# A change to a kernel

A Trainium2 kernel in raw Bass. Each change is traced through the code before it is run; then its result is given, and at the end why.

## The inputs

From the reference program:

~~~python
D_MODEL = 1024
BATCH = 1
SEQ = 256
DEPTH = 2
N_A_LAYERS = DEPTH // 2
N_B_LAYERS = DEPTH - N_A_LAYERS
CONV_WIDTH = 3
D_FF = ((8 * D_MODEL // 3 + 127) // 128) * 128
HEAD_DIM = 128
N_HEADS = D_MODEL // HEAD_DIM
BLOCK_SIZE = 256
TOP_K_BLOCKS = 3
Q_CHUNK = 128
EPS = 1e-6
kernel_name = "yoco_shortconv_moba_convffn"
_drawn_inputs = setup_inputs
def setup_inputs(seed: int = 0) -> dict:
    key = jax.random.key(seed)
    ks = jax.random.split(key, 16)
    D, F = D_MODEL, D_FF
    def nrm(k, shape, fan_in):
        return jax.random.normal(k, shape, jnp.float32) * (fan_in ** -0.5)
    def gain(k, shape):
        return 1.0 + 0.05 * jax.random.normal(k, shape, jnp.float32)
    return {
        "x": jax.random.normal(ks[0], (BATCH, SEQ, D), jnp.float32),
        "norm_mix": gain(ks[1], (DEPTH, D)),
        "norm_ffn": gain(ks[2], (DEPTH, D)),
        "ffn_w_up": nrm(ks[3], (DEPTH, D, 2 * F), D),
        "ffn_conv": nrm(ks[4], (DEPTH, CONV_WIDTH, F), CONV_WIDTH),
        "ffn_conv_b": 0.01 * jax.random.normal(ks[5], (DEPTH, F), jnp.float32),
        "ffn_w_down": nrm(ks[6], (DEPTH, F, D), F),
        "a_w_in": nrm(ks[7], (N_A_LAYERS, D, 3 * D), D),
        "a_conv": nrm(ks[8], (N_A_LAYERS, CONV_WIDTH, D), CONV_WIDTH),
        "a_w_out": nrm(ks[9], (N_A_LAYERS, D, D), D),
        "kv_norm": gain(ks[10], (D,)),
        "w_kv": nrm(ks[11], (D, 2 * D), D),
        "b_w_q": nrm(ks[12], (N_B_LAYERS, D, D), D),
        "b_w_o": nrm(ks[13], (N_B_LAYERS, D, D), D),
        "final_norm": gain(ks[14], (D,)),
    }
def setup_inputs(seed=0):
    import zlib
    import numpy as np
    out = dict(_drawn_inputs(seed))
    spreads = {}
    factors = {'ffn_conv_b': 8.0, 'kv_norm': 3.929}
    for name, (base, spread) in spreads.items():
        noise = np.random.default_rng([zlib.crc32(name.encode()), seed]).standard_normal(out[name].shape)
        drawn = base * np.exp(spread * noise) if base else spread * noise
        out[name] = __import__('jax').numpy.asarray(drawn.astype(out[name].dtype))
    for name, factor in factors.items():
        out[name] = (out[name] * factor).astype(out[name].dtype)
    return out
~~~

## The kernel

This version passes the check below. Parts that the changes do not touch are left out, as marked.

~~~python
from contextlib import ExitStack
import concourse.bass as bass
from concourse import mybir
F32 = mybir.dt.float32
F32R = mybir.dt.float32r
ALU = mybir.AluOpType
ACT = mybir.ActivationFunctionType
AX_X = mybir.AxisListType.X
P = 128
EPS = 1e-6
# ... lines 11 to 23 stand in the diff
    SCALE = float(P) ** -0.5
    SLOPE = [2.0 ** (-8.0 * (h + 1) / NH) for h in range(NH)]
    assert S == 2 * P and D == 1024 and UNITS * 2 * P == F and COLS == 2 * D and UNITS % 4 == 3
    A_IN, A_B, A_OUT = 0, KD, KD + KD // 2
    FFN = [A_OUT + KD // 2, 0]
    V0 = FFN[0] + 3 * UNITS
    KQ0 = V0 + KD // 2
# ... lines 31 to 36 stand in the diff
    assert TURN % RAW == 0 and TURN % SPLIT == 0
    AHEAD = [FFN[0] + 1, V0 + 1, FFN[1] + 1]
# ... lines 39 to 61 left out
    assert place(V0 - 2) == place(V0 + 2) == place(V0 + 6) and place(V0 - 1) == place(V0 + 3) == place(V0 + 5)
    def gate_slot(l, j):
# ... lines 64 to 75 stand in the diff
        def sb(name, shape, dt=F32):
            return ctx.enter_context(nc.sbuf_tensor(name, shape, dt))
        def sem(name):
            return ctx.enter_context(nc.semaphore(name))
        raw = sb("raw", [P, RAW, COLS])
        wgt = sb("wgt", [P, 2, SPLIT + 1, COLS], F32R)
        xs = sb("xs", [P, 2, D])
        hA = sb("hA", [P, 2, KD, S], F32R)
# ... lines 84 to 86 left out
        v_lo = sb("v_lo", [P, 2, D], F32R)
        kq_hi = sb("kq_hi", [P, 2, 2, 512], F32R)
# ... lines 89 to 103 stand in the diff
        tail_ms = sb("tail_ms", [P, 1])
        rstd = sb("rstd", [P, 2])
        minus_half = sb("minus_half", [P, 1])
        mx = sb("mx", [P, 2, 2])
        nbias = sb("nbias", [P, 2, 2])
# ... lines 109 to 118 stand in the diff
        whole = scratch[:, 1024:2048].rearrange("p (b e n) -> p b e n", b=2, e=2)
        a_whole = gain[:].rearrange("p (b e n) -> p b e n", b=2, e=2)
        act_hi = kq_hi[:].rearrange("p a b n -> p (a b n)").rearrange("p (u e n) -> p u e n", u=4, e=2)
        act_lo = kq_lo[:].rearrange("p a b n -> p (a b n)").rearrange("p (u e n) -> p u e n", u=4, e=2)
        pair = [ctx.enter_context(nc.psum_tensor(f"pair{i}", [P, 2, 512], F32)) for i in range(2)]
        acc = [[ctx.enter_context(nc.psum_tensor(f"acc{t}{h}", [P, 512], F32)) for h in range(2)] for t in range(2)]
        by_rows = [pair[t][:, 0, :] for t in range(2)]
        tr = [pair[h][:, 1, :] for h in range(2)]
# ... lines 127 to 137 stand in the diff
        w_lo_ready = sem("w_lo_ready")
        ahead_hi = sem("ahead_hi")
        ahead_lo = sem("ahead_lo")
# ... lines 141 to 150 stand in the diff
        c_scaled = sem("c_scaled")
        x_new = sem("x_new")
        squared = sem("squared")
# ... lines 154 to 156 left out
        normed_ready = sem("normed_ready")
        x_T = sem("x_T")
        kv_scaled = sem("kv_scaled")
        late_normed = sem("late_normed")
        opening_copied = sem("opening_copied")
# ... lines 162 to 172 stand in the diff
        a_sum = sem("a_sum")
        cx_ready = sem("cx_ready")
# ... lines 175 to 210 left out
        tail_scaled = sem("tail_scaled")
# ... lines 212 to 230 stand in the diff
            return 2 * (l * (UNITS - 1) + j - 1) + b + 1
        def head_bank(h):
            return pair[0][:, h % 2, :] if h >= NH - 2 else acc[h // 2 % 2][h % 2][:]
# ... lines 234 to 309 stand in the diff
                sp.wait_ge(tail_scaled, h + 1)
                sp.dma_start(out_rows[:, 1, cols], normed[:, 1, cols]).then_inc(stored, 16)
            sp.wait_ge(stored, 80)
        @block.gpsimd
        def _(pool):
# ... lines 315 to 317 left out
            pool.memset(ident[:], 0.0).then_inc(zeroed, 1)
            pool.memset(minus_half[:], -0.5).then_inc(zeroed, 1)
# ... lines 320 to 326 stand in the diff
                root(0, t)
            pool.wait_ge(inv_all_ready, 1)
            for i in range(KD // 2):
                pool.wait_ge(a_sum, a_turn(i, 0))
# ... lines 331 to 346 left out
        def _(act):
            def hi(s, turn=None):
                act.wait_ge(landed[s % RAW], after(16 * (s // RAW + 1), turn, 16 * (TURN // RAW)))
                if s >= SPLIT:
                    act.wait_ge(slot_done, after(before(s) + 1, turn, TURN))
                act.activation(split_slot(s)[0], raw[:, s % RAW, :], ACT.Copy).then_inc(w_hi_ready, 2 if s + 1 in AHEAD else 1)
            def hi_ahead(o):
# ... lines 354 to 357 left out
                act.activation(split_slot(s)[0], raw[:, s % RAW, :], ACT.Copy).then_inc(ahead_hi, 1)
            def square(z, t, h):
                part = xs[:, t, 512 * h:512 * h + 512]
                if z:
# ... lines 362 to 388 stand in the diff
            def boundary(r, n):
# ... lines 390 to 471 left out
            def exp(h):
                e = h % 2
                act.wait_ge(nbias_ready, h + 1)
                for t, cols in ((0, slice(0, 128)), (1, slice(128, 384))):
                    act.activation(logits[:, e, cols], logits[:, e, cols], ACT.Exp, bias=nbias[:, e, t:t + 1],
                                   scale=SCALE, accum_out=psums[:, e, t:t + 1]).then_inc(exp_ready, 1)
            def kq_copy(i):
                act.wait_ge(slot_done, KQ0 + i + 1)
# ... lines 480 to 486 stand in the diff
                act.activation(kq_hi[:, i // 2 % 2, i % 2, :].rearrange("p (e n) -> p e n", e=2), whole[:, i % 2],
                               ACT.Copy).then_inc(kq_hi_ready, 1)
# ... lines 489 to 494 left out
            def first_quarter_hi(q):
                act.wait_ge(*((first_landed[q], 16) if q < 3 else (landed[0], 16)))
                part = slice(q * COLS // 4, (q + 1) * COLS // 4)
                act.activation(split_slot(0)[0][:, part], raw[:, 0, part],
                               ACT.Copy).then_inc(first_hi if q < 3 else w_hi_ready, 1)
            def second_half_hi(g):
                act.wait_ge(*((landed[1], 16) if g else (second_landed, 16)))
# ... lines 502 to 540 stand in the diff
                hi(2 * i + 3)
                mixer_cross(i, 1)
# ... lines 543 to 554 left out
            load_gain(1)
# ... lines 556 to 561 stand in the diff
            v(0, 0)
            hi(V0 + 3)
# ... lines 564 to 630 left out
        def _(dve):
            def lo(s, turn=None):
                dve.wait_ge(w_hi_ready, after(s + 1, turn, TURN))
                whi, wlo = split_slot(s)
                dve.tensor_tensor(wlo, raw[:, s % RAW, :], whi.bitcast(F32),
                                  ALU.subtract).then_inc(w_lo_ready, 2 if s + 1 in AHEAD else 1)
# ... lines 637 to 642 left out
            def lo_ahead(o):
                dve.wait_ge(ahead_hi, o + 1)
                whi, wlo = split_slot(AHEAD[o])
                dve.tensor_tensor(wlo, raw[:, AHEAD[o] % RAW, :], whi.bitcast(F32), ALU.subtract).then_inc(ahead_lo, 1)
            def residual(r, t, h):
                dve.wait_ge(*((slot_done, LAST[r] + 1) if t and h else (acc_done, 3 * r + 2 * t + h + 1)))
                part = xs[:, t, 512 * h:512 * h + 512]
                if r:
                    dve.tensor_tensor(part, part, acc[t][h][:], ALU.add).then_inc(x_new, 1)
                else:
                    dve.wait_ge(rstd_ready, t + 1)
# ... lines 654 to 662 stand in the diff
            def apply_gain(n, t, h):
                dve.wait_ge(gain_in, 16 * (GAINED.index(n) + 1))
                dve.wait_ge(x_new, step4(STAT[n] - 1, t, h))
                cols = slice(512 * h, 512 * h + 512)
                dve.tensor_tensor(normed[:, t, cols], xs[:, t, cols], gain[:, cols], ALU.mult).then_inc(gained, 1)
            def normalise(n, t):
                dve.wait_ge(rstd_ready, 2 * STAT[n] + t + 1)
                for h in range(2):
                    cols = slice(512 * h, 512 * h + 512)
                    if n == 2:
                        dve.wait_ge(x_new, step4(1, t, h))
                        dve.tensor_scalar(normed[:, t, cols], xs[:, t, cols], rstd[:, t:t + 1], None,
                                          ALU.mult).then_inc(normed_ready, 1)
                    else:
                        dve.wait_ge(gained, step4(GAINED.index(n), t, h))
                        dve.tensor_scalar(normed[:, t, cols], normed[:, t, cols], rstd[:, t:t + 1], None,
# ... lines 679 to 694 stand in the diff
                                      ALU.subtract).then_inc(h_lo_ready, 1)
# ... lines 696 to 779 left out
            def a_whole_sum(i, b):
                dve.wait_ge(a_cross, a_turn(i, b))
                dve.tensor_tensor(a_whole[:, b], a_whole[:, b], main[b], ALU.add).then_inc(a_sum, 1)
            c_all, cx = a_whole[:, 0], a_whole[:, 1]
            def conv_a(i):
                dve.wait_ge(a_sum, a_turn(i, 1))
                dve.wait_ge(c_scaled, i + 1)
                dve.tensor_tensor(cx, c_all, cx, ALU.mult).then_inc(cx_ready, 1)
# ... lines 788 to 794 stand in the diff
                                             in1=conv_out[:, f, 1:S], op0=ALU.mult, op1=ALU.add).then_inc(a_conv_op, 1)
                    dve.wait_ge(a_conv_op, 2 * f + 2)
                    dve.scalar_tensor_tensor(out=conv_out[:, f, 2:S], in0=cx[:, e, 0:S - 2], scalar=tap[0],
                                             in1=conv_out[:, f, 2:S], op0=ALU.mult, op1=ALU.add).then_inc(a_conv_done, 1)
# ... lines 799 to 831 left out
            def normal_probs(h):
# ... lines 833 to 835 left out
                dve.wait_ge(rinv_ready, h + 1)
# ... lines 837 to 854 stand in the diff
            def second_half_lo(g):
                dve.wait_ge(*((w_hi_ready, 2) if g else (second_hi, 1)))
# ... lines 857 to 892 stand in the diff
                lo(2 * i + 3)
                a_whole_sum(i, 1)
# ... lines 895 to 1003 left out
        def _(pe):
# ... lines 1005 to 1009 left out
            def wait_slot(s, turn=None):
                if s in AHEAD:
                    pe.wait_ge(ahead_lo, AHEAD.index(s) + 1)
                    return
                pe.wait_ge(w_lo_ready, after(s + 1, turn, TURN))
            def project(s, b, hid, halves):
# ... lines 1016 to 1027 left out
                    return last
                for turn_of, run in enumerate((narrow, both) if b else (both, narrow)):
# ... lines 1030 to 1041 stand in the diff
                    for k in ks:
                        w = slice(256 * k + P * e, 256 * k + P * e + P)
                        pe.matmul(pair[b][:, e, :].rearrange("p (a n) -> p a n", a=2), whi[:, w], hA[:, :, k, :],
                                  start=k == 0, stop=False)
            def part_narrow(s, b, ks):
                wlo = split_slot(s)[1]
                for e in range(2):
                    for k in ks:
                        w = slice(256 * k + P * e, 256 * k + P * e + P)
                        last = pe.matmul(pair[b][:, e, 0:S], wlo[:, w], hA[:, 0, k, :], start=False, stop=k == KD - 1)
                return last
            def rows_of_two(s, t, n=None, late=None):
# ... lines 1054 to 1056 left out
                for g in range(2):
                    for k in range(4 * g, 4 * g + 4):
                        w = slice(256 * k, 256 * k + 256)
# ... lines 1060 to 1072 stand in the diff
                ah, al = [part[:, P * t:P * t + P] for part in left[e]]
                wh, wl = [[w[:, D * e + 512 * h:D * e + 512 * h + 512] for h in range(2)] for w in split_slot(s)]
# ... lines 1075 to 1078 left out
                for h in range(2):
                    last = pe.matmul(acc[t][h][:], al, wh[h], start=False, stop=h == closes)
# ... lines 1081 to 1089 stand in the diff
                    last.then_inc(x_T, 1)
            def accumulate_half(s, left, t, h, closes=True):
                whi, wlo = split_slot(s)
# ... lines 1093 to 1177 left out
            def ffn(l, n):
                open_two(FFN[l], n)
                two_after_opening(gate_slot(l, 1), l)
                gate_up(l, 2)
                pe.wait_ge(squared, step4(2 * l + 1, 1, 1))
                down(l, 2)
                for j in range(3, UNITS):
                    gate_up(l, j)
                    down(l, j)
                j = UNITS - 2
                U = l * UNITS + j
                ends = (FFN[l] + 3 * UNITS - 2, act_pair(j), (act_lo_ready, U + 1), act_pair(j + 1), (act_lo_ready, U + 2))
                if l:
# ... lines 1191 to 1244 stand in the diff
            for k in range(KD // 2):
                pe.wait_ge(a_sum, a_turn(KD // 2 - 1 + k // 2, k % 2))
# ... lines 1247 to 1259 left out
            rows_of_two(V0 + 2, 1).then_inc(slot_done, 2)
            wait_slot(KQ0)
# ... lines 1262 to 1268 stand in the diff
                dst = head_bank(h)
# ... lines 1270 to 1322 left out
            out_rows_of(1, 0).then_inc(slot_done, 1)
            weigh(2 * p)
# ... lines 1325 to 1342 stand in the diff
~~~

## The check

Each version is built for the chip and then run in the instruction-level simulator with its race detector on. The run must end, and the outputs must be finite and agree with the reference within bounds. A version can fail by a data race, a semaphore race, a deadlock, NaN or inf, wrong values, a read of memory that it has not written, or a refusal by the build. The simulator fills memory that was never written with NaN and refuses most reads of bytes that still belong to an earlier tile. The race detector takes semaphore waits and drains, with what follows from them, as order. Queue order serves between TensorE's matmuls and transposes, except in the row-tile case below; on another engine it does not order a compute instruction's write after an earlier compute instruction's read, whatever the distance. It also counts as data races, when nothing orders them, two engines on one PSUM bank and 32-partition quadrant, reads included; two matmuls from different row tiles of one tiling mode into one bank and quadrant; and two Pool instructions in which different Q7 cores both read or both write the same 16 partitions, the cores being counted from each operand's start partition. A wait on an engine's compute instruction covers its earlier compute instructions. Most reads of SBUF or PSUM bytes last written under another tensor's name are refused, padding included.

## Change 1, to the kernel above

~~~diff
--- before.py
+++ after.py
@@ -11,13 +11,30 @@
 RAW = 6
 SPLIT = 3
 MASKED = -1e30
-def build(nc, x, norm_mix, norm_ffn, ffn_w_up, ffn_conv, ffn_conv_b, ffn_w_down,
-          a_w_in, a_conv, a_w_out, kv_norm, w_kv, b_w_q, b_w_o, final_norm, out):
+def slot_order(D, F):
+    units = F // 256
+    order = []
+    for i in range(D // 256):
+        order += [("a_w_in", 0, D + 256 * i, False), ("a_w_in", 0, 2 * D + 256 * i, False)]
+    order += [("a_w_in", 0, 256 * i, False) for i in range(D // 256)]
+    order += [("a_w_out", 0, 256 * i, True) for i in range(D // 256)]
+    def ffn(l):
+        pieces = []
+        for j in range(units):
+            pieces += [("ffn_w_up", l, 256 * j, False), ("ffn_w_up", l, F + 256 * j, False)]
+            if j >= 2:
+                pieces.append(("ffn_w_down", l, 256 * (j - 2), True))
+        return pieces + [("ffn_w_down", l, 256 * j, True) for j in (units - 2, units - 1)]
+    order += ffn(0)
+    order += [("w_kv", None, D + 256 * i, False) for i in (0, 1, 3, 2)]
+    for i in range(D // 256):
+        order += [("w_kv", None, 256 * i, False), ("b_w_q", 0, 256 * i, False)]
+    order += [("b_w_o", 0, 256 * i, True) for i in range(D // 256)]
+    return order + ffn(1)
+def build(nc, x, start_x, weights, params, norm_ffn, final_norm, out, F, TAPS):
     _, S, D = x.shape
-    F = ffn_conv.shape[2]
     KD = D // P
     NH = D // P
-    TAPS = ffn_conv.shape[1]
     UNITS = F // (2 * P)
     FT = F // P
     COLS = KD * 256
@@ -31,6 +48,7 @@
     O0 = KQ0 + KD
     FFN[1] = O0 + KD // 2
     SLOTS = FFN[1] + 3 * UNITS
+    assert tuple(weights.shape) == (SLOTS, P, COLS)
     LOOPED = 4
     TURN = 3 * LOOPED
     TURNS = (UNITS - 3) // LOOPED
@@ -64,12 +82,6 @@
         return FFN[l] + (2 * j if j < 2 else 3 * j - 2)
     def after(n, turn, step):
         return n if turn is None else n + step * turn
-    def rows(w):
-        return w.rearrange("(k p) n -> p k n", p=P)
-    in_rows, aout_rows = rows(a_w_in[0]), rows(a_w_out[0])
-    kv_rows, q_rows, o_rows = rows(w_kv), rows(b_w_q[0]), rows(b_w_o[0])
-    up_rows = [rows(ffn_w_up[l]) for l in range(2)]
-    down_rows = [rows(ffn_w_down[l]) for l in range(2)]
     x_rows = x[0].rearrange("(t p) n -> p t n", p=P)
     out_rows = out[0].rearrange("(t p) n -> p t n", p=P)
     with ExitStack() as ctx:
@@ -89,15 +101,13 @@
         kq_lo = sb("kq_lo", [P, 2, 2, 512], F32R)
         pt_hi = sb("pt_hi", [P, 2, 384], F32R)
         pt_lo = sb("pt_lo", [P, 2, 384], F32R)
-        scratch = sb("scratch", [P, 2 * D])
+        staged = sb("staged", [P, KD + 2 * D])
         gain = sb("gain", [P, D])
         dist = sb("dist", [P, 384])
         ident = sb("ident", [P, P])
-        par_rows = sb("par_rows", [P, 3, P])
-        a_par = sb("a_par", [P, (TAPS + 1) * KD])
-        g_par = sb("g_par", [P, KD])
+        warm_tile = sb("warm_tile", [P, P])
+        par = sb("par", [P, TAPS * KD + 2 * ((TAPS + 1) * FT + KD)])
         inv_ms = sb("inv_ms", [P, 2])
-        f_par = sb("f_par", [P, 2, (TAPS + 1) * FT + KD])
         sumsq = sb("sumsq", [P, 2, 2])
         msq = sb("msq", [P, 2, 2])
         tail_sq = sb("tail_sq", [P, 1])
@@ -109,10 +119,14 @@
         psums = sb("psums", [P, 2, 2])
         rinv = sb("rinv", [P, 2, 2])
         hB = wgt[:, :, SPARE, :].rearrange("p a (k n) -> p a k n", k=KD)
-        normed = scratch[:].rearrange("p (t n) -> p t n", t=2)
+        g_par = staged[:, 0:KD]
+        scratch = staged[:, KD:KD + 2 * D]
+        x_T0 = scratch.rearrange("p (k n) -> p k n", k=KD)
+        a_par = par[:, 0:TAPS * KD]
+        f_par = par[:, TAPS * KD:].rearrange("p (l n) -> p l n", l=2)
+        normed = scratch.rearrange("p (t n) -> p t n", t=2)
         inv_all = dist[:, 0:S]
-        x_scaled = scratch[:].rearrange("p (h t k n) -> p h t k n", h=2, t=2, k=4)
-        conv_out = scratch[:].rearrange("p (f n) -> p f n", f=KD)
+        conv_out = scratch.rearrange("p (f n) -> p f n", f=KD)
         glu = scratch[:, 0:1024].rearrange("p (b e n) -> p b e n", b=2, e=2)
         logits = scratch[:, 0:768].rearrange("p (e n) -> p e n", e=2)
         opening = scratch[:, 1024:2048].rearrange("p (t n) -> p t n", t=2)
@@ -127,11 +141,12 @@
         main = [pair[b][:, :, 0:256] for b in range(2)]
         cross = [pair[b][:, :, 256:512] for b in range(2)]
         landed = [sem(f"landed{r}") for r in range(RAW)]
-        x_in = [[sem(f"x_in_{t}{h}") for h in range(2)] for t in range(2)]
+        x_in = [sem(f"x_in_{t}") for t in range(2)]
+        x_T_in = [sem(f"x_T_in{q}") for q in range(4)]
         gain_in = sem("gain_in")
         gained = sem("gained")
-        g_par_in = sem("g_par_in")
         par_in = sem("par_in")
+        warmed = sem("warmed")
         consts = sem("consts")
         zeroed = sem("zeroed")
         w_hi_ready = sem("w_hi_ready")
@@ -141,10 +156,6 @@
         slot_done = sem("slot_done")
         rows_done = sem("rows_done")
         acc_done = sem("acc_done")
-        g_par_T = sem("g_par_T")
-        g_par_ready = sem("g_par_ready")
-        par_T = sem("par_T")
-        par_ready = sem("par_ready")
         inv_ready = sem("inv_ready")
         inv_T = sem("inv_T")
         inv_all_ready = sem("inv_all_ready")
@@ -162,11 +173,17 @@
         opening_T = sem("opening_T")
         first_landed = [sem(f"first_landed{q}") for q in range(3)]
         second_landed = sem("second_landed")
+        third_landed = sem("third_landed")
+        start_hi_ready = sem("start_hi_ready")
+        start_lo_ready = sem("start_lo_ready")
+        start_w_hi = sem("start_w_hi")
         first_hi = sem("first_hi")
         early_lo = sem("early_lo")
         first_lo = sem("first_lo")
         second_hi = sem("second_hi")
         second_lo = sem("second_lo")
+        third_hi = sem("third_hi")
+        third_lo = sem("third_lo")
         h_hi_ready = sem("h_hi_ready")
         h_lo_ready = sem("h_lo_ready")
         a_cross = sem("a_cross")
@@ -212,19 +229,18 @@
         def split_slot(s):
             return wgt[:, 0, place(s), :], wgt[:, 1, place(s), :]
         STAT = [0, 1, 2, 2, 3, 4]
-        GAIN = [norm_mix[0], norm_ffn[0], kv_norm, norm_mix[1], norm_ffn[1], final_norm]
+        GAIN = {1: norm_ffn[0], 4: norm_ffn[1], 5: final_norm}
         HID = [hA, hA, hA, hB, hA]
         LAST = [A_OUT + KD // 2 - 1, FFN[0] + 3 * UNITS - 1, O0 + KD // 2 - 1, FFN[1] + 3 * UNITS - 1]
         GAINED = [1, 4, 5]
+        def hidden(n, t, h):
+            return step4(n - 1, t, h)
         def turned(n, t, h):
-            return step4(n if n < 3 else n - 1, t, h)
+            return hidden(n if n < 3 else n - 1, t, h)
         def by_feature(t, h):
             return normed[:, t, 512 * h:512 * h + 512].rearrange("p (k n) -> p k n", k=4)
         def step4(n, t, h):
             return 4 * n + 2 * t + h + 1
-        def start_step(t, h):
-            return 2 * h + t + 1
-        BY_HALF = [(t, h) for h in range(2) for t in range(2)]
         def a_turn(i, b):
             return 2 * i + b + 1
         def f_turn(l, j, b):
@@ -234,76 +250,37 @@
         block = ctx.enter_context(nc.Block())
         @block.sync
         def _(sp):
-            def load(s, src, turn=None):
+            def load(s):
                 if s >= RAW:
-                    sp.wait_ge(w_lo_ready, after(s - RAW + 1, turn, TURN))
+                    sp.wait_ge(w_lo_ready, s - RAW + 1)
                 if s == RAW:
                     sp.wait_ge(early_lo, 1)
-                sp.dma_start(raw[:, s % RAW, :].rearrange("p (k n) -> p k n", k=src.shape[1]), src).then_inc(landed[s % RAW], 16)
-            def wide(w, c0):
-                return w[:, :, bass.ds(c0, 256)]
-            def ffn_loads(l, j, turn=None):
-                s, at = gate_slot(l, j), after(j, turn, LOOPED)
-                load(s, wide(up_rows[l], at * 256), turn)
-                load(s + 1, wide(up_rows[l], at * 256 + F), turn)
-                if j >= 2:
-                    load(s + 2, down_rows[l][:, bass.ds(at * 2 - 4, 2), :], turn)
-            def ffn_stream(l):
-                for j in range(3):
-                    ffn_loads(l, j)
-                with sp.Fori(0, TURNS) as turn:
-                    for j in range(3, 3 + LOOPED):
-                        ffn_loads(l, j, turn)
-                for i in range(2):
-                    j = UNITS - 2 + i
-                    load(FFN[l] + 3 * UNITS - 2 + i, down_rows[l][:, 2 * j:2 * j + 2, :])
-            def x_block(t, h):
-                sp.dma_start(xs[:, t, 512 * h:512 * h + 512], x_rows[:, t, 512 * h:512 * h + 512]).then_inc(x_in[t][h], 16)
+                sp.dma_start(raw[:, s % RAW, :], weights[s]).then_inc(landed[s % RAW], 16)
+            def load_half(s, g, landing):
+                part = slice(g * COLS // 2, (g + 1) * COLS // 2)
+                sp.dma_start(raw[:, s, part], weights[s, :, part]).then_inc(landing, 16)
+            def x_columns(q):
+                part = slice(KD + 512 * q if q else 0, KD + 512 * (q + 1))
+                sp.dma_start(staged[:, part], start_x[:, part]).then_inc(x_T_in[q], 16)
             def first_quarter(q):
-                part = raw[:, 0, :].rearrange("p (q k n) -> p q k n", q=4, n=256)[:, q]
-                sp.dma_start(part, in_rows[:, 2 * q:2 * q + 2, D:D + 256]).then_inc(first_landed[q] if q < 3 else landed[0], 16)
-            x_block(0, 0)
-            x_block(1, 0)
-            first_quarter(0)
-            x_block(0, 1)
-            first_quarter(1)
-            x_block(1, 1)
-            first_quarter(2)
-            first_quarter(3)
-            halves = raw[:, 1, :].rearrange("p (g k n) -> p g k n", g=2, n=256)
-            for g, landing in enumerate((second_landed, landed[1])):
-                sp.dma_start(halves[:, g], in_rows[:, 4 * g:4 * g + 4, 2 * D:2 * D + 256]).then_inc(landing, 16)
-                if g == 0:
-                    sp.dma_start(par_rows[KD:(TAPS + 1) * KD, 0, :],
-                                 a_conv[0].rearrange("t (k n) -> (t k) n", n=P)).then_inc(par_in, 16)
-                    for l in range(2):
-                        sp.dma_start(par_rows[0:TAPS * FT, 1 + l, :],
-                                     ffn_conv[l].rearrange("t (k n) -> (t k) n", n=P)).then_inc(par_in, 16)
-                        sp.dma_start(par_rows[TAPS * FT:(TAPS + 1) * FT, 1 + l, :],
-                                     ffn_conv_b[l].rearrange("(k n) -> k n", n=P)).then_inc(par_in, 16)
-                    for l, weight in enumerate((kv_norm, norm_mix[1])):
-                        sp.dma_start(par_rows[(TAPS + 1) * FT:(TAPS + 1) * FT + KD, 1 + l, :],
-                                     weight.rearrange("(k n) -> k n", n=P)).then_inc(par_in, 16)
-            load(2, wide(in_rows, D + 256))
-            load(3, wide(in_rows, 2 * D + 256))
-            for i in range(2, KD // 2):
-                load(A_IN + 2 * i, wide(in_rows, D + 256 * i))
-                load(A_IN + 2 * i + 1, wide(in_rows, 2 * D + 256 * i))
-            for i in range(KD // 2):
-                load(A_B + i, wide(in_rows, 256 * i))
-            for i in range(KD // 2):
-                load(A_OUT + i, aout_rows[:, 2 * i:2 * i + 2, :])
-            ffn_stream(0)
-            for i in range(KD // 2):
-                load(V0 + i, wide(kv_rows, D + 256 * (0, 1, 3, 2)[i]))
-            for i in range(KD // 2):
-                load(KQ0 + 2 * i, wide(kv_rows, 256 * i))
-                load(KQ0 + 2 * i + 1, wide(q_rows, 256 * i))
-            for i in range(KD // 2):
-                load(O0 + i, o_rows[:, 2 * i:2 * i + 2, :])
-            ffn_stream(1)
+                part = slice(q * COLS // 4, (q + 1) * COLS // 4)
+                sp.dma_start(raw[:, 0, part], weights[0, :, part]).then_inc(first_landed[q] if q < 3 else landed[0], 16)
+            def x_tile(t):
+                sp.dma_start(xs[:, t, :], x_rows[:, t, :]).then_inc(x_in[t], 16)
+            for q in range(4):
+                x_columns(q)
+                first_quarter(q)
+            load_half(1, 0, second_landed)
+            load_half(1, 1, landed[1])
+            x_tile(0)
+            load_half(2, 0, third_landed)
+            x_tile(1)
+            load_half(2, 1, landed[2])
+            sp.dma_start(par[:], params).then_inc(par_in, 16)
+            for s in range(3, SLOTS):
+                load(s)
             for h in range(2):
-                sp.wait_ge(normed_ready, step4(5, 0, h))
+                sp.wait_ge(normed_ready, hidden(5, 0, h))
                 sp.dma_start(out_rows[:, 0, 512 * h:512 * h + 512],
                              normed[:, 0, 512 * h:512 * h + 512]).then_inc(stored, 16)
             for h, cols in enumerate((slice(0, 512), slice(768, 1024))):
@@ -320,7 +297,7 @@
             pool.wait_ge(zeroed, 2)
             pool.affine_select(out=ident[:], in_=ident[:], compare_op=ALU.not_equal, fill=1.0, base=0,
                                pattern=[[-1, P]], channel_multiplier=1).then_inc(consts, 1)
-            pool.wait_ge(first_hi, 1)
+            pool.wait_ge(start_w_hi, 1)
             early = [w[:, 0:COLS // 4] for w in split_slot(0)]
             pool.tensor_tensor(early[1], raw[:, 0, 0:COLS // 4], early[0].bitcast(F32), ALU.subtract).then_inc(early_lo, 1)
             for t in range(2):
@@ -362,27 +339,24 @@
                     act.wait_ge(x_new, step4(z - 1, t, h))
                     spare = acc[t][h][:]
                 else:
-                    act.wait_ge(x_in[t][h], 16)
-                    if t or h:
-                        act.wait_ge(squared, start_step(t, h) - 1)
-                    spare = gain[:, 0:512]
+                    act.wait_ge(x_in[t], 16)
+                    spare = acc[t][h][:]
                 act.activation(spare, part, ACT.Square, accum_out=sumsq[:, t, h:h + 1]).then_inc(squared, 1)
-            def start_hi(t, h):
-                act.wait_ge(normed_ready, start_step(t, h))
-                act.activation(hA[:, 0, 4 * h:4 * h + 4, P * t:P * t + P], x_scaled[:, h, t],
-                               ACT.Copy).then_inc(h_hi_ready, 1)
+            def start_hi(k):
+                act.wait_ge(x_T_in[k // 2], 16)
+                act.activation(hA[:, 0, k, :], x_T0[:, k, :], ACT.Copy, scale=g_par[:, k:k + 1]).then_inc(start_hi_ready, 1)
             def h_hi(n, t, h):
                 if n == 2:
                     act.wait_ge(kv_scaled, 2 * t + h + 1)
                 elif n == 3:
-                    act.wait_ge(normed_ready, step4(3, t, h))
+                    act.wait_ge(normed_ready, hidden(3, t, h))
                 else:
                     act.wait_ge(x_T, turned(n, t, h))
                 part = by_feature(t, h) if n in (2, 3) else tr[h].rearrange("p (k n) -> p k n", k=4)
                 act.activation(HID[n][:, 0, 4 * h:4 * h + 4, P * t:P * t + P], part, ACT.Copy).then_inc(h_hi_ready, 1)
             def load_gain(n):
                 if n > 1:
-                    act.wait_ge(normed_ready, step4(GAINED[GAINED.index(n) - 1], 1, 1))
+                    act.wait_ge(normed_ready, hidden(GAINED[GAINED.index(n) - 1], 1, 1))
                 else:
                     act.wait_ge(gated, KD // 2)
                 act.dma_start(gain[:], GAIN[n].rearrange("(a n) -> a n", a=1).to_broadcast([P, D])).then_inc(gain_in, 16)
@@ -480,7 +454,7 @@
                 if i >= 2:
                     act.wait_ge(kq_lo_ready, i - 1)
                 else:
-                    act.wait_ge(h_lo_ready, step4(3, 1, i))
+                    act.wait_ge(h_lo_ready, hidden(3, 1, i))
                 act.activation(whole[:, i % 2], cross[i % 2], ACT.Copy).then_inc(kq_cross, 1)
             def kq(i):
                 act.wait_ge(kq_sum, i + 1)
@@ -502,39 +476,41 @@
                 part = slice(g * COLS // 2, (g + 1) * COLS // 2)
                 act.activation(split_slot(1)[0][:, part], raw[:, 1, part],
                                ACT.Copy).then_inc(w_hi_ready if g else second_hi, 1)
-            act.dma_start(par_rows[0:KD, 0, :], norm_mix[0].rearrange("(k n) -> k n", n=P)).then_inc(g_par_in, 16)
+            def third_half_hi(g):
+                act.wait_ge(*((landed[2], 16) if g else (third_landed, 16)))
+                part = slice(g * COLS // 2, (g + 1) * COLS // 2)
+                act.activation(split_slot(2)[0][:, part], raw[:, 2, part],
+                               ACT.Copy).then_inc(w_hi_ready if g else third_hi, 1)
+            for k in range(4):
+                start_hi(k)
+            for q in (1, 2, 3):
+                first_quarter_hi(q)
+                if q < 3:
+                    start_hi(2 * q + 2)
+                    start_hi(2 * q + 3)
+            second_half_hi(0)
+            second_half_hi(1)
             square(0, 0, 0)
-            start_hi(0, 0)
-            start_hi(1, 0)
-            first_quarter_hi(0)
-            first_quarter_hi(1)
-            start_hi(0, 1)
-            start_hi(1, 1)
-            first_quarter_hi(2)
-            first_quarter_hi(3)
-            second_half_hi(0)
-            square(0, 1, 0)
-            second_half_hi(1)
             square(0, 0, 1)
-            square(0, 1, 1)
             def mixer_cross(i, b):
                 if i < KD // 2:
                     act.wait_ge(slot_done, A_IN + 2 * i + b + 1)
                     if i:
                         act.wait_ge(*((a_conv_done, 2 * i) if b else (cx_ready, i)))
-                    elif b == 0:
-                        act.wait_ge(squared, 4)
                 else:
                     act.wait_ge(slot_done, A_B + 2 * (i - KD // 2) + b + 1)
                     k = 2 * (i - KD // 2) + b
                     act.wait_ge(*((gated, k - 1) if k >= 2 else (a_conv_done, KD) if k else (cx_ready, KD // 2)))
                 act.activation(a_whole[:, b], cross[b], ACT.Copy).then_inc(a_cross, 1)
             mixer_cross(0, 0)
-            hi(2)
+            third_half_hi(0)
+            square(0, 1, 0)
+            square(0, 1, 1)
+            mixer_cross(0, 1)
+            third_half_hi(1)
             act.wait_ge(inv_T, 1)
             act.activation(inv_all, acc[0][0][:, 0:S], ACT.Copy).then_inc(inv_all_ready, 1)
             hi(3)
-            mixer_cross(0, 1)
             hi(4)
             for i in range(1, KD // 2):
                 mixer_cross(i, 0)
@@ -556,6 +532,7 @@
             hi(A_OUT + 2)
             hi(A_OUT + 3)
             hi(A_OUT + 4)
+            act.wait_ge(par_in, 16)
             boundary(0, 1)
             ffn(0)
             shared_boundary()
@@ -654,9 +631,9 @@
                     dve.scalar_tensor_tensor(out=part, in0=acc[t][h][:], scalar=rstd[:, t:t + 1], in1=part,
                                              op0=ALU.mult, op1=ALU.add).then_inc(x_new, 1)
             def mean_square(z, t):
-                dve.wait_ge(squared, step4(z, t, 0) if z else start_step(t, 0))
+                dve.wait_ge(squared, step4(z, t, 0))
                 dve.tensor_scalar(msq[:, t, 0:1], sumsq[:, t, 0:1], 1.0 / D, EPS, ALU.mult, ALU.add).then_inc(ms_part, 1)
-                dve.wait_ge(squared, step4(z, t, 1) if z else start_step(t, 1))
+                dve.wait_ge(squared, step4(z, t, 1))
                 dve.wait_ge(ms_part, 2 * z + t + 1)
                 dve.tensor_scalar(msq[:, t, 1:2], sumsq[:, t, 1:2], 1.0 / D, msq[:, t, 0:1],
                                   ALU.mult, ALU.add).then_inc(ms_full, 1)
@@ -679,16 +656,16 @@
                                           ALU.mult).then_inc(normed_ready, 1)
             def feature_scale(n, t):
                 for h in range(2):
-                    dve.wait_ge(x_T, step4(2, t, h))
+                    dve.wait_ge(x_T, hidden(2, t, h))
                     if n == 3:
-                        dve.wait_ge(h_lo_ready, step4(2, t, h))
+                        dve.wait_ge(h_lo_ready, hidden(2, t, h))
                     at = (TAPS + 1) * FT + 4 * h
                     weights = f_par[:, n - 2, at:at + 4].unsqueeze(2).to_broadcast([P, 4, P])
                     dve.tensor_tensor(by_feature(t, h), acc[t][h][:].rearrange("p (k n) -> p k n", k=4), weights,
                                       ALU.mult).then_inc(kv_scaled if n == 2 else normed_ready, 1)
             def h_lo(n, t):
                 for h in range(2):
-                    dve.wait_ge(h_hi_ready, step4(n, t, h))
+                    dve.wait_ge(h_hi_ready, hidden(n, t, h))
                     dve.tensor_tensor(HID[n][:, 1, 4 * h:4 * h + 4, P * t:P * t + P],
                                       by_feature(t, h) if n in (2, 3) else tr[h].rearrange("p (k n) -> p k n", k=4),
                                       HID[n][:, 0, 4 * h:4 * h + 4, P * t:P * t + P].bitcast(F32),
@@ -788,7 +765,7 @@
                 dve.wait_ge(cx_ready, i + 1)
                 for e in range(2):
                     f = 2 * i + e
-                    tap = [a_par[:, (c + 1) * KD + f:(c + 1) * KD + f + 1] for c in range(TAPS)]
+                    tap = [a_par[:, c * KD + f:c * KD + f + 1] for c in range(TAPS)]
                     dve.tensor_scalar(conv_out[:, f, :], cx[:, e, :], tap[2], None, ALU.mult).then_inc(a_conv_op, 1)
                     dve.wait_ge(a_conv_op, 2 * f + 1)
                     dve.scalar_tensor_tensor(out=conv_out[:, f, 1:S], in0=cx[:, e, 0:S - 1], scalar=tap[1],
@@ -837,18 +814,16 @@
                 for t, cols in ((0, slice(0, 128)), (1, slice(128, 384))):
                     dve.tensor_scalar(logits[:, e, cols], logits[:, e, cols], rinv[:, e, t:t + 1], None,
                                       ALU.mult).then_inc(probs_ready, 1)
-            def scaled(t, h):
-                dve.wait_ge(x_T, start_step(t, h))
-                weights = g_par[:, 4 * h:4 * h + 4].unsqueeze(2).to_broadcast([P, 4, P])
-                dve.tensor_tensor(x_scaled[:, h, t], acc[t][h][:].rearrange("p (k n) -> p k n", k=4), weights,
-                                  ALU.mult).then_inc(normed_ready, 1)
-            def start_lo(t, h):
-                dve.wait_ge(h_hi_ready, start_step(t, h))
-                cols = slice(P * t, P * t + P)
-                dve.tensor_tensor(hA[:, 1, 4 * h:4 * h + 4, cols], x_scaled[:, h, t],
-                                  hA[:, 0, 4 * h:4 * h + 4, cols].bitcast(F32), ALU.subtract).then_inc(h_lo_ready, 1)
+            def start_lo(k):
+                dve.wait_ge(start_hi_ready, k + 1)
+                dve.scalar_tensor_tensor(out=hA[:, 1, k, :], in0=x_T0[:, k, :], scalar=g_par[:, k:k + 1],
+                                         in1=hA[:, 0, k, :].bitcast(F32), op0=ALU.mult,
+                                         op1=ALU.subtract).then_inc(start_lo_ready, 1)
+            def start_weights():
+                dve.wait_ge(first_landed[0], 16)
+                dve.tensor_copy(split_slot(0)[0][:, 0:COLS // 4], raw[:, 0, 0:COLS // 4]).then_inc(start_w_hi, 1)
             def first_quarter_lo(q):
-                dve.wait_ge(*((first_hi, q + 1) if q < 3 else (w_hi_ready, 1)))
+                dve.wait_ge(*((first_hi, q) if q < 3 else (w_hi_ready, 1)))
                 whi, wlo = [w[:, q * COLS // 4:(q + 1) * COLS // 4] for w in split_slot(0)]
                 dve.tensor_tensor(wlo, raw[:, 0, q * COLS // 4:(q + 1) * COLS // 4], whi.bitcast(F32),
                                   ALU.subtract).then_inc(first_lo if q < 3 else w_lo_ready, 1)
@@ -857,36 +832,34 @@
                 whi, wlo = [w[:, g * COLS // 2:(g + 1) * COLS // 2] for w in split_slot(1)]
                 dve.tensor_tensor(wlo, raw[:, 1, g * COLS // 2:(g + 1) * COLS // 2], whi.bitcast(F32),
                                   ALU.subtract).then_inc(w_lo_ready if g else second_lo, 1)
-            dve.wait_ge(g_par_T, 1)
-            dve.tensor_copy(g_par[:], pair[1][:, 0, 0:KD]).then_inc(g_par_ready, 1)
-            dve.wait_ge(g_par_ready, 1)
-            scaled(0, 0)
-            scaled(1, 0)
-            start_lo(0, 0)
-            start_lo(1, 0)
-            scaled(0, 1)
-            first_quarter_lo(1)
-            scaled(1, 1)
-            start_lo(0, 1)
-            start_lo(1, 1)
-            for q in range(2, 4):
+            def third_half_lo(g):
+                dve.wait_ge(*((w_hi_ready, 3) if g else (third_hi, 1)))
+                whi, wlo = [w[:, g * COLS // 2:(g + 1) * COLS // 2] for w in split_slot(2)]
+                dve.tensor_tensor(wlo, raw[:, 2, g * COLS // 2:(g + 1) * COLS // 2], whi.bitcast(F32),
+                                  ALU.subtract).then_inc(w_lo_ready if g else third_lo, 1)
+            dve.memset(warm_tile[:], 1.0).then_inc(warmed, 1)
+            start_lo(0)
+            start_weights()
+            for k in range(1, 4):
+                start_lo(k)
+            for q in range(1, 4):
                 first_quarter_lo(q)
+                if q < 3:
+                    start_lo(2 * q + 2)
+                    start_lo(2 * q + 3)
             second_half_lo(0)
+            a_whole_sum(0, 0)
+            second_half_lo(1)
             mean_square(0, 0)
+            third_half_lo(0)
             mean_square(0, 1)
             dve.wait_ge(ms_full, 2)
             dve.reciprocal(inv_ms[:], msq[:, :, 1]).then_inc(inv_ready, 1)
-            second_half_lo(1)
-            a_whole_sum(0, 0)
-            lo(2)
-            dve.wait_ge(par_T, 1)
-            dve.tensor_copy(a_par[:], acc[0][1][:, 0:(TAPS + 1) * KD]).then_inc(par_ready, 1)
-            for l in range(2):
-                dve.tensor_copy(f_par[:, l, :], acc[1][l][:, 0:(TAPS + 1) * FT + KD]).then_inc(par_ready, 1)
-            dve.wait_ge(par_ready, 3)
+            a_whole_sum(0, 1)
+            third_half_lo(1)
+            dve.wait_ge(par_in, 16)
+            conv_a(0)
             lo(3)
-            a_whole_sum(0, 1)
-            conv_a(0)
             lo(4)
             for i in range(1, KD // 2):
                 a_whole_sum(i, 0)
@@ -1030,12 +1003,6 @@
                     for e in halves:
                         last = run(e, turn_of == 0)
                 return last
-            def start_transposes(t, h):
-                pe.wait_ge(x_in[t][h], 16)
-                for k in range(4):
-                    last = pe.transpose(acc[t][h][:, P * k:P * k + P],
-                                        xs[:, t, 512 * h + P * k:512 * h + P * k + P], ident[:])
-                last.then_inc(x_T, 1)
             def part_both(s, b, ks):
                 whi = split_slot(s)[0]
                 for e in range(2):
@@ -1060,13 +1027,13 @@
                         if late and k == KD - 1:
                             late()
                         if n is not None and k % 4 == 0:
-                            pe.wait_ge(h_hi_ready, step4(n, t, g))
+                            pe.wait_ge(h_hi_ready, hidden(n, t, g))
                         for part in range(2):
                             pe.matmul(dst, hA[:, 0, k, tok], wgt[:, part, a:b + 1:b - a, w], start=k == 0 and part == 0, stop=False)
                     for k in range(4 * g, 4 * g + 4):
                         w = slice(256 * k, 256 * k + 256)
                         if n is not None and k % 4 == 0:
-                            pe.wait_ge(h_lo_ready, step4(n, t, g))
+                            pe.wait_ge(h_lo_ready, hidden(n, t, g))
                         last = pe.matmul(dst, hA[:, 1, k, tok], wgt[:, 0, a:b + 1:b - a, w], start=False, stop=k == KD - 1)
                 return last
             def accumulate(s, left, t, e, first=False, closes=None):
@@ -1081,9 +1048,9 @@
                 return last
             def transposes(n, t):
                 for h in range(2):
-                    pe.wait_ge(*((late_normed, 1) if (n, t, h) == (2, 1, 1) else (normed_ready, step4(n, t, h))))
-                    if n or t:
-                        pe.wait_ge(h_lo_ready, step4(n, t, h) - 2)
+                    pe.wait_ge(*((late_normed, 1) if (n, t, h) == (2, 1, 1) else (normed_ready, hidden(n, t, h))))
+                    if n > 1 or t:
+                        pe.wait_ge(h_lo_ready, hidden(n, t, h) - 2)
                     for k in range(4):
                         last = pe.transpose((acc[t][h] if n == 2 else tr[h])[:, P * k:P * k + P],
                                             normed[:, t, 512 * h + P * k:512 * h + P * k + P], ident[:])
@@ -1191,54 +1158,49 @@
                     finish_last(*ends)
                 else:
                     finish(*ends, 2)
-            pe.wait_ge(consts, 1)
-            def warm(count):
-                for _ in range(count):
-                    pe.matmul(pair[1][:, 1, 0:P], ident[:], ident[:], start=True, stop=True)
-            warm(1)
-            pe.wait_ge(g_par_in, 16)
-            pe.transpose(pair[1][:, 0, 0:KD], par_rows[0:KD, 0, :], ident[0:KD, 0:KD]).then_inc(g_par_T, 1)
+            pe.wait_ge(warmed, 1)
+            for _ in range(16):
+                pe.matmul(pair[1][:, 1, 0:P], warm_tile[:], warm_tile[:], start=True, stop=True)
             def first_both(q):
-                pe.wait_ge(*((first_hi, q + 1) if q < 3 else (w_hi_ready, 1)))
-                part_both(0, 0, (2 * q, 2 * q + 1))
+                for k in (2 * q, 2 * q + 1):
+                    pe.wait_ge(start_lo_ready, k + 1)
+                    if k % 2 == 0:
+                        pe.wait_ge(*((start_w_hi, 1) if q == 0 else (first_hi, q) if q < 3 else (w_hi_ready, 1)))
+                    part_both(0, 0, (k,))
             def first_narrow(q):
                 pe.wait_ge(*((early_lo, 1) if q == 0 else (first_lo, q) if q < 3 else (w_lo_ready, 1)))
                 return part_narrow(0, 0, (2 * q, 2 * q + 1))
-            warm(2)
-            start_transposes(0, 0)
-            warm(1)
-            start_transposes(1, 0)
-            warm(3)
-            start_transposes(0, 1)
-            pe.wait_ge(h_lo_ready, start_step(1, 0))
             first_both(0)
-            start_transposes(1, 1)
-            first_both(1)
-            first_narrow(0)
-            first_narrow(1)
-            pe.wait_ge(h_lo_ready, start_step(1, 1))
-            first_both(2)
-            first_both(3)
-            first_narrow(2)
+            for q in range(1, 4):
+                first_both(q)
+                first_narrow(q - 1)
             first_narrow(3).then_inc(slot_done, 1)
             for g in range(2):
                 pe.wait_ge(*((w_hi_ready, 2) if g else (second_hi, 1)))
                 part_both(1, 1, range(4 * g, 4 * g + 4))
+            for g in range(2):
+                pe.wait_ge(*((w_lo_ready, 2) if g else (second_lo, 1)))
+                last = part_narrow(1, 1, range(4 * g, 4 * g + 4))
+            last.then_inc(slot_done, 1)
+            pe.wait_ge(a_sum, a_turn(0, 0))
+            for g in range(2):
+                pe.wait_ge(*((w_hi_ready, 3) if g else (third_hi, 1)))
+                part_both(2, 0, range(4 * g, 4 * g + 4))
+            pe.wait_ge(consts, 1)
             pe.wait_ge(inv_ready, 1)
             for t in range(2):
                 last = pe.transpose(acc[0][0][:, P * t:P * t + P], inv_ms[:, t:t + 1].to_broadcast([P, P]), ident[:])
             last.then_inc(inv_T, 1)
-            pe.wait_ge(par_in, 16 * 7)
-            R0, R1 = (TAPS + 1) * KD, (TAPS + 1) * FT + KD
-            pe.transpose(acc[0][1][:, 0:R0], par_rows[0:R0, 0, :], ident[0:R0, 0:R0])
-            for l in range(2):
-                last = pe.transpose(acc[1][l][:, 0:R1], par_rows[0:R1, 1 + l, :], ident[0:R1, 0:R1])
-            last.then_inc(par_T, 1)
             for g in range(2):
-                pe.wait_ge(*((w_lo_ready, 2) if g else (second_lo, 1)))
-                last = part_narrow(1, 1, range(4 * g, 4 * g + 4))
+                pe.wait_ge(*((w_lo_ready, 3) if g else (third_lo, 1)))
+                last = part_narrow(2, 0, range(4 * g, 4 * g + 4))
             last.then_inc(slot_done, 1)
-            for i in range(1, KD // 2):
+            pe.wait_ge(a_sum, a_turn(0, 1))
+            pe.wait_ge(w_hi_ready, 4)
+            part_both(3, 1, range(KD))
+            wait_slot(3)
+            part_narrow(3, 1, range(KD)).then_inc(slot_done, 1)
+            for i in range(2, KD // 2):
                 for b in range(2):
                     pe.wait_ge(a_sum, a_turn(i - 1, b))
                     wide_slot(A_IN + 2 * i + b, b, hA)
@@ -1262,7 +1224,7 @@
             pe.wait_ge(v_lo_ready, 3)
             project(KQ0, 0, hA, (0, 1)).then_inc(slot_done, 1)
             pe.wait_ge(v_lo_ready, 4)
-            pe.wait_ge(h_lo_ready, step4(3, 1, 1))
+            pe.wait_ge(h_lo_ready, hidden(3, 1, 1))
             wide_slot(KQ0 + 1, 1, hB)
             def scores(h):
                 e, par = h % 2, h // 2 % 2
@@ -1325,18 +1287,35 @@
             weigh(2 * p + 1)
             finish(O0 + 2, mix_pair(2), (mix_lo_ready, KD // 2 + 6), mix_pair(3), (mix_lo_ready, KD // 2 + 8), 4)
             ffn(1, 4)
-_INS = ["x", "norm_mix", "norm_ffn", "ffn_w_up", "ffn_conv", "ffn_conv_b", "ffn_w_down", "a_w_in", "a_conv",
-        "a_w_out", "kv_norm", "w_kv", "b_w_q", "b_w_o", "final_norm"]
 def kernel(**inputs):
     import numpy as np
     import concourse.bacc as bacc
     from concourse.bass_utils import run_bass_kernel_spmd
+    named = {name: np.asarray(a) for name, a in inputs.items()}
+    D, F, TAPS = named["x"].shape[2], named["ffn_conv"].shape[2], named["a_conv"].shape[1]
+    def columns(a):
+        return a.reshape(-1, P).T
+    def slot(name, layer, at, by_rows):
+        w = named[name] if layer is None else named[name][layer]
+        if by_rows:
+            return w[at:at + 256].reshape(2, P, D).transpose(1, 0, 2).reshape(P, -1)
+        return w[:, at:at + 256].reshape(D // P, P, 256).transpose(1, 0, 2).reshape(P, -1)
+    arrays = {
+        "in_x": named["x"],
+        "in_start_x": np.concatenate([columns(named["norm_mix"][0])]
+                                     + [named["x"][0].T.reshape(D // P, P, -1).transpose(1, 0, 2).reshape(P, -1)], axis=1),
+        "in_weights": np.stack([slot(*piece) for piece in slot_order(D, F)]),
+        "in_params": np.concatenate([columns(named["a_conv"][0])]
+                                    + [columns(row) for l, norm in enumerate((named["kv_norm"], named["norm_mix"][1]))
+                                       for row in (named["ffn_conv"][l], named["ffn_conv_b"][l], norm)], axis=1),
+        "in_norm_ffn": named["norm_ffn"],
+        "in_final_norm": named["final_norm"],
+    }
     nc = bacc.Bacc("TRN2", target_bir_lowering=False, num_devices=1)
-    arrays, args = {}, []
-    for name in _INS:
-        a = np.ascontiguousarray(inputs[name])
-        arrays[f"in_{name}"] = a
-        args.append(nc.dram_tensor(f"in_{name}", a.shape, mybir.dt.from_np(a.dtype), kind="ExternalInput").ap())
+    args = []
+    for name in arrays:
+        a = arrays[name] = np.ascontiguousarray(arrays[name])
+        args.append(nc.dram_tensor(name, a.shape, mybir.dt.from_np(a.dtype), kind="ExternalInput").ap())
     args.append(nc.dram_tensor("out", arrays["in_x"].shape, F32, kind="ExternalOutput").ap())
-    build(nc, *args)
+    build(nc, *args, F, TAPS)
     return run_bass_kernel_spmd(nc, [arrays], core_ids=[0]).results[0]["out"]
~~~

### Trace

1. The diff, hunk by hunk.
 - `slot_order` is added and `build` takes `start_x, weights, params, F, TAPS`; a shape assert is added; the `rows` views go.
 - SBUF: `staged` replaces `scratch` and holds `g_par`; `warm_tile` and `par` replace `par_rows`, `a_par`, `f_par`; `x_T0` aliases `conv_out`.
 - Semaphores: `x_in` becomes per tile; `x_T_in`, `warmed`, `start_*` and `third_*` are new; `g_par_*`, `par_T` and `par_ready` go.
 - `hidden(n)=step4(n-1)` shifts waits on `h_hi_ready`, `h_lo_ready`, `normed_ready` and `x_T`.
 - Sync queue: unrolled loads. Pool: waits `start_w_hi`.
 - ACT: `square` spills into `acc`; `start_hi(k)`, third halves, a `par_in` wait.
 - DVE: `start_lo(k)`, `start_weights`, third halves, tap index `c * KD + f`.
 - PE: start transposes go; slots 0 to 3 are explicit; the loop starts at 2. Host: packing.

2. Does the packing match the loads it replaces? D=1024 and F=2816 give 11 units. The slots number 16+33+4+8+4+33=98, and `slot_order` yields 8+4+4, 33, 4, 8, 4, 33. FFN piece j=5 sits at 3·5-2=13: two up pieces, then down rows 256·3, which the old `at * 2 - 4` = 6 blocks of 128 also gave. The last pair uses j=9, 10. V order is (0,1,3,2) in both. Wide pieces are `(8,128,256)` transposed to p,k,n and row pieces `(2,128,1024)` likewise. The `args` order matches the signature. `weights` inside `feature_scale` is a local name and does not shadow the load's.

3. Parameters: `columns(a_conv[0])` gives 24 columns t·8+k, so `c * KD + f` is right. Each f_par half is 66+22+8=96, and the total 24+192=216 equals the tile. Norms lie at (TAPS+1)*FT=88. start_x is 8+2048 columns, and `x_columns(0)` covers 0:520, the gains and k=0,1; q=3 covers 1544:2056. SBUF shrinks: 1536+128+32+768 bytes go, 32+512+864 come.

4. Loads: slot 0's last quarter alone raises `landed[0]` to 16, and slots 1 and 2 raise theirs by their second half. Slot 6 then brings `landed[0]` to 32, as `16 * (s // RAW + 1)` expects. Slot 6 waits `w_lo_ready` 1 and `early_lo`; DVE's read of quarter 0 precedes its `w_lo_ready`, and ACT's reads precede `w_hi_ready`, which DVE waited for. Slot 8 waits `w_lo_ready` 3, given by `third_half_lo(1)`. The mid-stream slot 30 waits 25, which the turn form gave too.

5. Slot 0 by hand. ACT `start_hi(0)` waits `x_T_in[0]`, which also brings `g_par`. DVE `start_lo(0)` waits `start_hi_ready` 1. PE k=0 waits `start_lo_ready` 1 and `start_w_hi`. For q=1 `first_hi` is 1, q=2 it is 2, q=3 `w_hi_ready` is 1; the lo counts are `early_lo`, `first_lo` 1, 2, `w_lo_ready` 1. The last k=7 waits 8. DVE interleaves k=4,5 after quarter 1 and k=6,7 after quarter 2, and ACT issues in the same order, so no cycle arises. `start=k == 0` opens each of the two banks once, and the narrow ones come later.

6. Is the DVE copy into the F32R slot legal? It is SBUF to SBUF, and DVE already writes F32R lows. The low part is raw minus the stored high, so the split is consistent whatever rounding is applied. ACT's `Copy` with a `[P,1]` scale: the Trainium skill's ScalarE page allows scale as a per-partition pointer. Whether the builder restricts it for Copy is not stated there; a small residue stays.

7. Slots 1 to 3, looking for a cycle. PE slot 1 needs `second_hi`, `w_hi_ready` 2, `second_lo`, `w_lo_ready` 2. DVE runs `second_half_lo(0)`, then `a_whole_sum(0, 0)`, waiting `a_cross` 1. ACT gives it after `slot_done` 1 and two squares on `x_in[0]`; none needs `second_lo`. PE then waits `a_sum` 1 before pair[0] is rewritten, covering both readers. ACT's `mixer_cross(0, 1)` needs `slot_done` 2, before slot 2 on PE. ACT then finishes `third_half_hi(1)` (count 3) before waiting `inv_T`. PE reaches `inv_ready` once squares 4 are done, which precede that mixer cross. DVE's `third_half_lo(1)` gives 3, then `conv_a(0)` waits `c_scaled` through Pool, `inv_all_ready` and `inv_T`; none needs `lo(3)`. Slot 3 takes `hi(3)` (4) and `lo(3)` (4). The loop from i=2 waits `a_turn(1, b)`.

8. Does `conv_a(0)` overwrite `x_T0` while it may be read? ACT's reads are covered by `start_hi_ready` 8. DVE's own earlier reads are not ordered by its queue. PE waited `start_lo_ready` 8 before `inv_T`; ACT, Pool and `c_scaled` carry that back to DVE, so the write is ordered.

9. `square` now writes PSUM `acc[t][h]`. The Trainium skill's PSUM page makes two engines in one bank and quadrant a collision. PE's first acc write is the `inv_ms` transpose, after `inv_ready`, hence after squares 4. Warm-up matmuls use pair[1] bank 1 only, which slot 1 opens again with start. The removed `squared, 4` wait in `mixer_cross` guarded `gain`, no longer a spill target. Squares now come in (0,0),(0,1),(1,0),(1,1), so `step4(0, t, h)` holds.

10. Counts after the start: four increments vanish from each of `normed_ready`, `x_T`, `h_hi_ready` and `h_lo_ready`. For n=1, `hidden(1,0,0)`=1; for n=3, 9; for n=5, 17. `turned(4)` becomes hidden(3)=9 on `x_T`, because n=3 adds no transposes. `transposes` at n=1, t=0 loses its lo wait, as no earlier reader of that kind exists; the preceding lines wait the last `a_sum`. `squared` and `x_new` keep step4, correctly. Waits in `open_two` and `shared_boundary` are left out; no verdict rests on them.

11. `par`: DVE waits `par_in` before the first tap; ACT waits before `boundary`. `ident` is used by PE only after `consts`; `warm_tile` is written under `warmed`.

12. No printed line yields a failure. The riskiest new access is `conv_out` over `x_T0`, closed by `start_lo_ready` through `inv_T` and `c_scaled`; what remains is the left-out counts and Copy's pointer scale. The forecast is a pass.

Verdict before the run: it passes the check (chance of passing: 83 in 100).

### Result

The version passed the check. It also gave the right result on a Trainium2 chip.

## Why change 1 passed

A near version failed with a semaphore race:

~~~text
SemaphoreRace: Activation (I-324) increments semaphore 147:first_hi from 1 to 2 and is not ordered after PE (I-2566)'s wait for it >= 1, which can be met by DVE (I-1322) (incremented it to 1) and also by this update: on hardware the wait may pass after either.
~~~

From that version to this one:

~~~diff
--- before.py
+++ after.py
@@ -177,4 +177,5 @@
         start_hi_ready = sem("start_hi_ready")
         start_lo_ready = sem("start_lo_ready")
+        start_w_hi = sem("start_w_hi")
         first_hi = sem("first_hi")
         early_lo = sem("early_lo")
@@ -297,5 +298,5 @@
             pool.affine_select(out=ident[:], in_=ident[:], compare_op=ALU.not_equal, fill=1.0, base=0,
                                pattern=[[-1, P]], channel_multiplier=1).then_inc(consts, 1)
-            pool.wait_ge(first_hi, 1)
+            pool.wait_ge(start_w_hi, 1)
             early = [w[:, 0:COLS // 4] for w in split_slot(0)]
             pool.tensor_tensor(early[1], raw[:, 0, 0:COLS // 4], early[0].bitcast(F32), ALU.subtract).then_inc(early_lo, 1)
@@ -821,7 +822,7 @@
             def start_weights():
                 dve.wait_ge(first_landed[0], 16)
-                dve.tensor_copy(split_slot(0)[0][:, 0:COLS // 4], raw[:, 0, 0:COLS // 4]).then_inc(first_hi, 1)
+                dve.tensor_copy(split_slot(0)[0][:, 0:COLS // 4], raw[:, 0, 0:COLS // 4]).then_inc(start_w_hi, 1)
             def first_quarter_lo(q):
-                dve.wait_ge(*((first_hi, q + 1) if q < 3 else (w_hi_ready, 1)))
+                dve.wait_ge(*((first_hi, q) if q < 3 else (w_hi_ready, 1)))
                 whi, wlo = [w[:, q * COLS // 4:(q + 1) * COLS // 4] for w in split_slot(0)]
                 dve.tensor_tensor(wlo, raw[:, 0, q * COLS // 4:(q + 1) * COLS // 4], whi.bitcast(F32),
@@ -1165,5 +1166,5 @@
                     pe.wait_ge(start_lo_ready, k + 1)
                     if k % 2 == 0:
-                        pe.wait_ge(*((first_hi, q + 1) if q < 3 else (w_hi_ready, 1)))
+                        pe.wait_ge(*((start_w_hi, 1) if q == 0 else (first_hi, q) if q < 3 else (w_hi_ready, 1)))
                     part_both(0, 0, (k,))
             def first_narrow(q):
~~~

The fragile place is quarter 0 of slot 0. Its high part is now made by DVE in `start_weights`, while ACT makes quarters 1 to 3. Nothing orders ACT's `first_quarter_hi(1)` against DVE's copy: ACT waits `first_landed[1]`, DVE waits `first_landed[0]`.

The near version let both raise `first_hi`. PE's wait for 1 expected DVE's increment, but ACT's could meet it. The message names that: ACT raises `first_hi` "from 1 to 2" unordered after PE's wait, which DVE or ACT may satisfy. PE I-2566 is likely `first_both(0)`, whose matmuls could then read quarter 0 before DVE writes it.

Here `then_inc(start_w_hi, 1)` has one incrementer, and PE's q=0 wait and Pool's wait use it. `first_hi` is left to ACT, so counts 1 and 2 mean quarters 1 and 2, as `(first_hi, q)` asks. In the kernel before the change ACT made all four quarters in order, which protected the shared name. The rule, that a wait must not be satisfiable by different unordered increments, comes from the message and the check.

The other risk, `conv_out` over `x_T0`, closes because PE waits `start_lo_ready` 8 before `slot_done` 1, ACT waits that before `a_cross`, and DVE waits `a_cross` before `conv_a(0)`.

The trace in hindsight. The forecast was right. Step 5 decided it in part: it listed `start_w_hi` for k=0 and `first_hi` 1 and 2, but never asked which engines raise each semaphore, the one point on which the near version failed.

Step 10 is false in "the preceding lines wait the last `a_sum`": the printed loop ends at `a_turn(4, 1)` = 10, while the A_B branch of `mixer_cross` serves i=4 and 5, up to 12. What covers the banks is likely the `normed_ready` wait, since it covers DVE's earlier sums.

Steps 7 and 8 used `c_scaled`, whose increment is left out. The result settles, for this build and run, step 6's doubt on `Copy` with a pointer scale and step 10's left-out counts.

To carry over. When part of a sequence made by one engine moves to a second engine, list every incrementer of the sequence's semaphore: if an increment left to the first engine can meet a wait in place of the moved part's increment, and is ordered neither after that increment nor after the wait that counts it, either order it so or give the moved part its own semaphore, and then the remaining wait counts shift by one.
